# A change to a kernel

A Trainium2 kernel in Tile. Each change is traced through the code before it is run; then its result is given, and at the end why.

## The inputs

From the reference program:

~~~python
D_MODEL = 1024
BATCH = 1
SEQ = 512
DEPTH = 1
MEM_LEN = 256
EPS = 1e-6
BRANCH_WIDTH = 512
N_BRANCH = 3
A_WIDTH = BRANCH_WIDTH
A_HEADS = 8
A_HEAD_DIM = A_WIDTH // A_HEADS
A_CONV = 4
RG_C = 8.0
B_HEADS = 4
B_DK = BRANCH_WIDTH // B_HEADS
B_DV = BRANCH_WIDTH // B_HEADS
B_CONV = 4
B_CHUNK = 64
C_WIDTH = BRANCH_WIDTH
C_GROUP = 16
C_GROUPS = C_WIDTH // C_GROUP
C_STATE = 64
X_HEADS = 4
X_HEAD_DIM = D_MODEL // X_HEADS
D_FF = 3 * D_MODEL
FFN_CONV = 3
IN_SPLITS = (A_WIDTH, A_WIDTH,
             B_HEADS * B_DK, B_HEADS * B_DK,
             B_HEADS * B_DV, B_HEADS * B_DV,
             B_HEADS, B_HEADS,
             C_WIDTH,
             N_BRANCH * D_MODEL)
D_IN = sum(IN_SPLITS)
kernel_name = "hybrid_rglru_deltanet_s5_block"
~~~

The reference program's inputs, by name, type and shape:

~~~text
x: float32 [1, 512, 1024]
mem: float32 [1, 256, 1024]
mix_norm: float32 [1, 1024]
w_in: float32 [1, 1024, 6664]
b_gate: float32 [1, 3072]
a_conv_w: float32 [1, 4, 512]
a_conv_b: float32 [1, 512]
a_w_r: float32 [1, 8, 64, 64]
a_b_r: float32 [1, 512]
a_w_i: float32 [1, 8, 64, 64]
a_b_i: float32 [1, 512]
a_lam: float32 [1, 512]
b_conv_w: float32 [1, 4, 1536]
b_a_log: float32 [1, 4]
b_dt_bias: float32 [1, 4]
b_norm: float32 [1, 128]
c_lam_re: float32 [1, 32, 64]
c_lam_im: float32 [1, 32, 64]
c_log_dt: float32 [1, 32]
c_b_re: float32 [1, 32, 64, 16]
c_b_im: float32 [1, 32, 64, 16]
c_c_re: float32 [1, 32, 16, 64]
c_c_im: float32 [1, 32, 16, 64]
c_d: float32 [1, 512]
c_glu_w: float32 [1, 512, 512]
c_glu_b: float32 [1, 512]
w_branch: float32 [1, 3, 512, 1024]
w_out: float32 [1, 1024, 1024]
xa_norm: float32 [1, 1024]
mem_norm: float32 [1, 1024]
xa_w_q: float32 [1, 1024, 1024]
xa_w_kv: float32 [1, 1024, 2048]
xa_w_o: float32 [1, 1024, 1024]
ffn_norm: float32 [1, 1024]
ffn_w_up: float32 [1, 1024, 6144]
ffn_conv_w: float32 [1, 3, 6144]
ffn_conv_b: float32 [1, 6144]
ffn_w_down: float32 [1, 3072, 1024]
final_norm: float32 [1024]
~~~

## The kernel

This version passes the check below. Parts that the changes do not touch are left out, as marked.

~~~python
from contextlib import ExitStack
import numpy as np
import concourse.bass as bass
import concourse.tile as tile
from concourse import mybir
F32 = mybir.dt.float32
F32R = mybir.dt.float32r
AF = mybir.ActivationFunctionType
ALU = mybir.AluOpType
AX = mybir.AxisListType
EPS = 1e-6
GA_N = (1, 2, 0)
CH = 1.14
LV = 0.91
XW = 20.0
VW = 13.0
GW = 20.0
SPD = 30.0
NW = 24.0
MY = 8.0
RW = 9.69
IY = 2.0
VY = 2.41
RY = 2.6
M0 = 2.86
HY = 2.79
HRW = 7.0
TY = 2.0
NS, NP, WB = 17, 2, 4
WARM = 6
XA, GA, Q_, K_, V_, Z_ = 0, 4, 8, 12, 16, 20
def weight_order():
    o = [("uc", t) for t in range(4)]
    for b in (K_, Q_, V_):
        o += [("in", b + t) for t in range(4)]
        if b == Q_:
            o.insert(-3, ("ba",))
    for t in range(4):
        o += [("in", XA + t), ("in", GA + t)]
    for br in (0, 2, 1):
        gt = lambda mp: [("gate", br * 8 + 2 * mp), ("gate", br * 8 + 2 * mp + 1)]
        ahead = GA_N[br]
        first = [k for mp in range(ahead) for k in gt(mp)]
        if br == 1:
            o += [("wk", m) for m in range(8)]
            o += [("wv", c, kp) for c in range(2) for kp in range(4)]
            o += [("in", Z_ + t) for t in range(4)]
        o += first
        if br == 2:
            o += [("glu", 0), ("glu", 1)]
        for mp in range(4):
            o += (gt(mp) if mp >= ahead else []) + [("br", br, mp)]
# ... lines 53 to 63 left out
ORDER = weight_order()
class Layout:
    def __init__(self, items):
        self.off = {}
        n = 0
        for name, w in items:
            self.off[name] = (n, w)
            n += w
        self.n = n
PAR = Layout([
    ("g_mix", 8), ("g_xa", 8), ("g_mem", 8), ("g_ffn", 8), ("g_fin", 8),
    ("b_gate", 24), ("a_cw", 16), ("a_cb", 4), ("a_br", 4), ("a_bi", 4), ("a_lam", 4),
    ("b_cw", 48), ("b_alog", 4), ("b_dtb", 4), ("b_norm", 1),
# ... lines 77 to 79 left out
CST = Layout([("ident", 128), ("ones", 128), ("triu", 128), ("pm", 128), ("nm", 128),
              ("q32", 64)])
class Kern:
    def __init__(self, ctx, tc, ap):
        self.tc, self.nc, self.ap = tc, tc.nc, ap
        self.sd = tc.nc.sync
        p = lambda name, bufs=1, **k: ctx.enter_context(tc.tile_pool(name=name, bufs=bufs, **k))
        self.cpool = p("const")
        self.raw = p("raw", 3)
        self.whi = p("whi", WB)
        self.wlo = p("wlo", WB)
        self.slots = p("slots", NS)
# ... lines 92 to 101 left out
    def slot(self, name, dt=F32):
        return self.slots.tile([128, 2048], dt, tag="slot", name=name)
    def t512(self, name, dt=F32):
        return self.tmp.tile([128, 512], dt, tag="t", name=name)
    def psm(self, name):
        return self.ps.tile([128, 512], F32, tag="m", name=name)
    def psd(self, name):
        return self.pd.tile([128, 512], F32, tag="d", name=name)
    def par(self, name):
        o, w = PAR.off[name]
        return self.P[:, o:o + w]
    def cst(self, name):
        o, w = CST.off[name]
        return self.C[:, o:o + w]
    def act(self, out, in_, func=AF.Copy, **k):
        return self.nc.scalar.activation(out=out, in_=in_, func=func, **k)
    def tt(self, out, a, b, op, eng=None):
        return (eng or self.nc.vector).tensor_tensor(out=out, in0=a, in1=b, op=op)
    def ts(self, out, a, s1, s2=None, op0=ALU.mult, op1=None, eng=None):
        e = eng or self.nc.vector
        if op1 is None:
            return e.tensor_scalar(out=out, in0=a, scalar1=s1, scalar2=None, op0=op0)
        return e.tensor_scalar(out=out, in0=a, scalar1=s1, scalar2=s2, op0=op0, op1=op1)
    def stt(self, out, a, s, b, op0, op1):
        return self.nc.vector.scalar_tensor_tensor(out=out, in0=a, scalar=s, in1=b, op0=op0, op1=op1)
    def mm(self, out, lhsT, rhs, start, stop):
        return self.nc.tensor.matmul(out, lhsT=lhsT, rhs=rhs, start=start, stop=stop)
    def tr(self, out, in_):
        return self.nc.tensor.transpose(out, in_, self.cst("ident"))
    def start(self, g):
        e = [g, 0.0]
        self.gens.append(e)
        return e
    def pump(self, us):
        for e in list(self.gens):
            e[1] -= us
            while e[1] <= 0:
                try:
                    e[1] += next(e[0]) or 2.6
                except StopIteration:
                    self.gens.remove(e)
                    break
    def drain(self, e):
        while e in self.gens:
            self.pump(1.3)
    def mms(self, ps, ws, xs, first=True, last=True, pump=True):
        nk = len(ws)
        us = 0.216 * ps.shape[-1] / 512
        acc = 0.0
        for k in range(nk):
            for q, (l, r) in enumerate(self.passes(ws[k], xs[k])):
                self.mm(ps, l, r, first and k == 0 and q == 0, last and k == nk - 1 and q == 2)
            acc += 3 * us
            if pump and acc > 1.2:
                self.pump(acc)
# ... lines 157 to 159 left out
    def mms3(self, ps, w, e, x, first, last):
        p = self.passes([z[:, e * 128:(e + 1) * 128] for z in w], x)
        for q, (l, r) in enumerate(p):
            self.mm(ps, l, r, first and q == 0, last and q == 2)
    def w_dma(self, upto):
        while self.dma_i < min(upto, len(ORDER)):
            i = self.dma_i
            t = self.raw.tile([128, 1024], F32, tag="raw", name=f"raw{i}")
            self.nc.sync.dma_start(out=t, in_=self.ap["wts"][i])
            self.rawt[i] = t
            self.dma_i += 1
    def w_split(self, upto):
        while self.split_i < min(upto, len(ORDER)):
            i = self.split_i
            self.w_dma(i + 1)
            r = self.rawt.pop(i)
            h = self.whi.tile([128, 1024], F32R, tag="hi", name=f"whi{i}")
            l = self.wlo.tile([128, 1024], F32R, tag="lo", name=f"wlo{i}")
            self.act(h, r)
            self.tt(l, r, h, ALU.subtract)
            self.wt[i] = (h, l)
            self.split_i += 1
    def wnext(self, key, ahead=WB - 1):
        i = self.wi
        assert ORDER[i] == key, (ORDER[i], key)
        self.wi += 1
        self.w_split(i + 1 + ahead)
        self.w_dma(self.split_i + 2)
        return self.wt.pop(i)
    @staticmethod
    def passes(w, x):
        (wh, wl), (xh, xl) = w, x
        return [(wh, xh), (wh, xl), (wl, xh)]
    def group(self, keys, xs, n=512, late=1, pump=True, kouter=False):
# ... lines 194 to 205 left out
        return pss
    def split(self, hi, lo, src, scale=1.0):
        if isinstance(scale, float) and scale == 1.0:
            ins = self.act(hi, src)
            self.tt(lo, src, hi, ALU.subtract)
        else:
            ins = self.act(hi, src, scale=scale)
            self.stt(lo, src, scale, hi, ALU.mult, ALU.subtract)
        return ins
    def kx(self, name):
        t = [self.slot(f"{name}{i}") for i in range(2)]
        self.xs = t
        return [t[k // 4][:, (k % 4) * 512:(k % 4 + 1) * 512] for k in range(8)]
    def kslots(self, name, nk=8, n=512, dt=F32R):
        per = 2048 // n
        hs = [self.slot(f"{name}h{i}", dt) for i in range((nk + per - 1) // per)]
        ls = [self.slot(f"{name}l{i}", dt) for i in range((nk + per - 1) // per)]
        v = lambda s, k: s[k // per][:, (k % per) * n:(k % per + 1) * n]
        return [(v(hs, k), v(ls, k)) for k in range(nk)]
    def sumsq(self, acc, k, x, nk, n=512, apart=0, eng=None):
        s = acc if k == 0 else self.t512("sq")[:, :n]
        self.act(s, x, AF.Square)
        if k > 0 and k < nk - apart:
            self.tt(acc, acc, s, ALU.add, eng)
        return s
    def rstd(self, parts, n=512, bc=True, name="r", copy=True, pin=False):
        nt = n // 128
        ps = self.psd("ssp")
        for i, a in enumerate(parts):
            for t in range(nt):
                self.mm(ps[:, t:t + 1], a[:, t * 128:(t + 1) * 128], self.cst("ones")[:, 0:1],
                        i == 0 and t == 0, i == len(parts) - 1 and t == nt - 1)
        rt = self.small.tile([128, 4], F32, tag="rt", name="rt")
        self.act(rt[:, :nt], ps[:, :nt], AF.Sqrt, scale=1.0 / 1024, bias=self.eps)
        ins = self.nc.vector.reciprocal(out=rt[:, :nt], in_=rt[:, :nt])
        if pin:
            self.tc.keep_in_program_order(ins)
        if not bc:
            return rt, None
        return rt, self.bcast_rows(rt[:, :nt], name, copy)
    def bcast_rows(self, rt, name, copy=True):
# ... lines 247 to 255 left out
        rb = self.small.tile([128, 512], F32, tag="rb", name="rb", bufs=1)
        self.act(rb[:, :nt * 128], ps[:, :nt * 128])
        return rb
    def run(self):
        nc = self.nc
        cp = self.cpool
        self.P = cp.tile([128, PAR.n], F32, name="par")
        self.C = cp.tile([128, CST.n], F32, name="cst")
        x = self.kx("x")
        self.eps = cp.tile([128, 1], F32, name="eps")
        xin = self.ap["xT"]
        w01 = [self.raw.tile([128, 1024], F32, tag="raw", name=f"raw{i}") for i in range(2)]
# ... lines 268 to 284 left out
        for i in range(NP):
            t = cp.tile([128, 515], F32, name=f"pad{i}")
# ... lines 287 to 292 left out
        acc = self.t512("acc")
        hl = [(self.whi.tile([128, 1024], F32R, tag="hi", name=f"whi{i}"),
               self.wlo.tile([128, 1024], F32R, tag="lo", name=f"wlo{i}")) for i in range(2)]
# ... lines 296 to 323 left out
    def mixer(self, x, xg, rb, pss, par5):
# ... lines 325 to 328 left out
        self.mg = None
        self.uperm = self.slot("uperm")
        def s5_delta():
            yield from par5
            yield from self.s5()
            self.s5_done = True
# ... lines 335 to 345 left out
        def qkv_evac(ps, t, rb=None):
            dst, h = {K_: self.kraw, Q_: self.qraw, V_: self.vraw}[t // 4 * 4], t % 4
            a = self.t512("cv")
            w = t - Q_
            self.conv(ps, bcw[:, w * 4:w * 4 + 4], 4, None, a, rb)
            self.act(dst[:, h * 512:(h + 1) * 512], a, AF.Silu)
        for t in list(range(K_, K_ + 4)) + list(range(Q_, Q_ + 4)) + list(range(V_, V_ + 4)):
# ... lines 353 to 355 left out
            if t == K_ + 3:
                self.wg = [cp.tile([128, 256], F32, name=f"wg{i}") for i in range(2)]
                for i in range(2):
                    self.wg_dma(i)
            if t == Q_:
# ... lines 361 to 373 left out
                self.ba = cp.tile([128, 4, 8], F32, name="ba")
# ... lines 375 to 391 left out
        hbg = cp.tile([128, 24], F32, name="hbg")
# ... lines 393 to 395 left out
        def gates(br, mp):
            tg = []
            for j in range(2):
                m = 2 * mp + j
                ps = self.group([("gate", br * 8 + m)], h)[0]
                u = self.t512("gu")
                self.act(u, ps, AF.Tanh, scale=0.5, bias=hbg[:, br * 8 + m:br * 8 + m + 1])
                tg.append(u)
            return tg
        for br in (0, 2, 1):
# ... lines 406 to 431 left out
            for mp in range(4):
                tg = tgs[mp] if mp < len(tgs) else gates(br, mp)
                w = self.wnext(("br", br, mp))
                for j in range(2):
# ... lines 436 to 438 left out
                    if br == 0:
                        self.stt(mv(m), tg[j], 1.0, ps, ALU.add, ALU.mult)
                    else:
                        t = self.t512("pr")
                        self.stt(t, tg[j], 1.0, ps, ALU.add, ALU.mult)
                        self.stt(mv(m), t, 0.5 if br == 2 else 1.0, mv(m), ALU.mult, ALU.add)
                    if br == 1:
                        self.split(*msp[m], mv(m))
        self.x = self.kx("x1")
        self.residual("out", msp, 0.5, "g_xa", first=True)
        self.attention()
    def residual(self, key, xs, scale, gname, first=False):
        acc = self.t512("acc2")
        xg = None
        groups = [[0, 1]] + [[m] for m in range(2, 8)]
        for g in groups:
            pss = self.group([(key, m) for m in g], xs, pump=False)
            for m, ps in zip(g, pss):
                if first:
                    x0 = self.t512("x0")
                    self.nc.sync.dma_start(out=x0, in_=self.ap["xT"][:, m])
                else:
                    x0 = self.x[m]
                self.stt(self.x[m], ps, scale, x0, ALU.mult, ALU.add)
                if xg is None:
                    xg = self.kslots("xg")
                self.split(*xg[m], self.x[m], self.par(gname)[:, m:m + 1])
                self.sumsq(acc, m, self.x[m], 8)
        self.xg, self.acc = xg, acc
    def delta(self):
        nc = self.nc
        sm = lambda name, w, dt=F32: self.cpool.tile([128, w], dt, name=name)
        hv = lambda t, h: t[:, h * 512:(h + 1) * 512]
        un = lambda t, h, n: t[:, h * 512 + n * 128:h * 512 + n * 128 + 128]
        u4 = lambda t: t.rearrange("p (n c) -> p n c", n=4)
        ktok, vtok = self.slot("ktok"), self.vraw
        ss = sm("ss", 32)
        for ti, (src, dst) in enumerate(((self.kraw, ktok), (self.qraw, None), (self.vraw, vtok))):
            for h in range(4):
                ps = self.psd("trp")
# ... lines 479 to 490 left out
        self.act(ss, ss, AF.Sqrt, bias=self.eps)
        nc.vector.reciprocal(out=ss, in_=ss)
        rk = ss[:, 0:16]
        self.ts(rq, ss[:, 16:32], 128 ** -0.5)
# ... lines 495 to 502 left out
        keT, qeT, kdec = self.kraw, self.qraw, ktok
        nA, qk = self.slot("nA"), self.slot("qk")
        Rl, gt, kd = sm("Rl", 16), sm("gt", 16), sm("kd", 16)
        Rs = self.slot("R")
        self.sd.dma_start(out=Rs, in_=self.gcd.rearrange("u c -> (u c)").partition_broadcast(128))
        yield RW
        for h in range(4):
            R = E = hv(Rs, h)
            D, DT = self.t512("D"), self.t512("DT")
# ... lines 512 to 534 left out
        dA = self.dr.tile([16, 4, 32, 32], F32, name="dA")
        dX = self.dr.tile([2, 16, 4, 32, 16], F32, name="dX")
        av = nA.rearrange("p (u c) -> p u c", u=16)
        for b in range(4):
            self.sd.dma_start(out=dA[:, b].rearrange("u i j -> i u j"), in_=av[32 * b:32 * b + 32, :, 32 * b:32 * b + 32])
        nBX = self.slot("nBX")
        nB, X32, tm = nBX[:, :1024], nBX[:, 1024:1536], nBX[:, 1536:]
        for s in range(2):
            self.sd.dma_start(out=nB[64 * s:64 * s + 64], in_=dA.rearrange("u b i j -> (u b) (i j)"))
        self.gz(X32, 0.0)
        self.gz(X32[0:64, 0:256:17], 1.0)
        self.gz(X32[64:128, 256:512:17], 1.0)
        yield NW
        nc.vector.memset(nB[:, 0::33], 1.0)
        for h in range(4):
            self.tt(u4(hv(ktok, h)), u4(hv(ktok, h)), kd[:, h * 4:h * 4 + 4].unsqueeze(2).to_broadcast([128, 4, 128]), ALU.mult)
        b3 = nB.rearrange("p (i j) -> p i j", i=32)
        x3 = X32.rearrange("p (i j) -> p i j", i=32)
        for i in range(1, 32):
            nj, nc_ = (i, i) if i < 16 else (i + 1, 16)
            o = tm[:, :nj * nc_].rearrange("p (c j) -> p c j", c=nc_)
            self.tt(o, b3[:, i, :nj].unsqueeze(1).to_broadcast([128, nc_, nj]),
                    x3[:, :nj, :nc_].rearrange("p j c -> p c j"), ALU.mult)
            nc.vector.tensor_reduce(out=x3[:, i, :nc_], in_=o, axis=AX.X, op=ALU.add)
            if i % 3 == 0 or i > 16:
                yield IY
        self.sd.dma_start(out=dX.rearrange("s u b i j -> (s u b) (i j)"), in_=X32)
        while not self.br0_done:
            yield
        X = self.slot("X")
        self.gz(X, 0.0)
        xv = X.rearrange("p (u c) -> p u c", u=16)
        for b in range(4):
            for s in range(2):
                c = 32 * b + 16 * s
                nc.gpsimd.dma_start(out=xv[32 * b:32 * b + 32, :, c:c + 16], in_=dX[s, :, b].rearrange("u i j -> i u j"))
        Z = self.slot("Zi")
        self.gz(Z[:, :1])
        self.sub_done = True
        yield XW
        for h in range(4):
            nc.vector.transpose(hv(Z, h), hv(X, h))
        msk = self.cst("q32")
        u8 = lambda t: t.rearrange("p (u c) -> p u c", u=8)
        sec = lambda t: t.rearrange("p (k s c) -> p k s c", s=2, c=32)[:, :, 1, :]
        Qt = []
        for gi in range(2):
            ps = self.psd("Qp")
            for u in range(8):
                uu = gi * 8 + u
                self.mm(ps[:96, u * 64:(u + 1) * 64].rearrange("p (k c) -> p k c", c=32),
                        un(nA, uu // 4, uu % 4)[:, :96], sec(un(Z, uu // 4, uu % 4)), True, True)
            yield LV
            Q = self.t512("Qt")
            self.tt(u8(Q[:96]), u8(ps[:96]), msk[:96].unsqueeze(1).to_broadcast([96, 8, 64]), ALU.mult)
            Qt.append(Q)
        for gi in range(2):
            ps = self.psd("Zp")
            for u in range(8):
                uu = gi * 8 + u
                self.mm(ps[:96, u * 64:(u + 1) * 64], un(X, uu // 4, uu % 4)[:96, :96], Qt[gi][:96, u * 64:(u + 1) * 64], True, True)
            yield LV
            zs = Z[:96, gi * 1024:(gi + 1) * 1024].rearrange("p (u k s c) -> p u k s c", u=8, s=2, c=32)[:, :, :, 1, :]
            self.tt(zs, zs, ps[:96].rearrange("p (u k c) -> p u k c", u=8, c=32), ALU.add)
        lo, up = slice(0, 64), slice(64, 128)
        lo8 = lambda t, g: t[lo, g * 1024:(g + 1) * 1024].rearrange("p (u c) -> p u c", u=8)
        for gi in range(2):
            ps = self.psd("trx")
            for u in range(8):
                self.nc.tensor.transpose(ps[lo, u * 64:(u + 1) * 64], un(Z, 2 * gi + u // 4, u % 4)[lo, lo], self.cst("ident")[lo, lo])
            yield LV
            self.act(lo8(X, gi)[:, :, lo], u8(ps[lo]))
        Qt = []
        for gi in range(2):
# ... lines 609 to 613 left out
            Q = self.t512("Qt")
# ... lines 615 to 628 left out
        S = None
        vt = lambda n: vtok.rearrange("p (h n c) -> p h n c", h=4, n=4)[:, :, n, :]
        for n in range(4):
# ... lines 632 to 640 left out
            else:
                nc.vector.tensor_copy(r3, vt(n))
            pv = self.psd("vn")
            for h in range(4):
                self.mm(pv[:, h * 128:(h + 1) * 128], un(Z, h, n), r[:, h * 128:(h + 1) * 128], True, True)
            yield CH
            vn = self.t512("vnew")
            self.act(vn, pv)
            if n < 3:
                pS = self.psd("Sp")
# ... lines 651 to 660 left out
            if n < 3:
                Sn = self.t512("S")
                for h in range(4):
                    c = slice(h * 128, (h + 1) * 128)
                    if S is None:
                        nc.vector.tensor_copy(Sn[:, c], pS[:, c])
                    else:
                        self.stt(Sn[:, c], S[:, c], gt[:, h * 4 + n:h * 4 + n + 1], pS[:, c], ALU.mult, ALU.add)
                S = Sn
# ... lines 670 to 678 left out
        self.act(oss, oss, AF.Sqrt, scale=1.0 / 128, bias=self.eps)
        nc.vector.reciprocal(out=oss, in_=oss)
        self.tt(o3, o3, rqn, ALU.mult)
        while not self.z_done:
            yield
        yb = self.kslots("yb", 4)
        z3 = self.z.rearrange("p (h n c) -> p h n c", h=4, n=4)
        full = self.slot("ybf")
        for n in range(4):
            self.tt(ov(n), ov(n),
# ... lines 689 to 693 left out
            self.stt(full.rearrange("p (h n c) -> p h n c", h=4, n=4)[:, :, n, :],
                     ps.rearrange("p (h c) -> p h c", h=4), self.par("b_norm"), z3[:, :, n, :], ALU.mult, ALU.mult)
        for h in range(4):
            self.split(*yb[h], hv(full, h))
        self.yb = yb
    def gt(self, out, a, b, op):
        return self.pin(self.nc.gpsimd.tensor_tensor(out=out, in0=a, in1=b, op=op))
    def gs(self, out, a, s1, s2=None, op0=ALU.mult, op1=None):
        return self.pin(self.ts(out, a, s1, s2, op0, op1, eng=self.nc.gpsimd))
    def gz(self, out, v=0.0):
        return self.pin(self.nc.gpsimd.memset(out, v))
    def pin(self, ins):
        self.tc.keep_in_program_order(ins)
        return ins
    def exp(self, out, x, k, r, e):
        M = 12582912.0
# ... lines 710 to 725 left out
    def delta_gates(self):
        sm = lambda name, w: self.cpool.tile([128, w], F32, name=name)
# ... lines 728 to 772 left out
        self.gcd = self.dr.tile([16, 128], F32, name="gcd")
# ... lines 774 to 776 left out
    def wg_dma(self, i):
        self.sd.dma_start(out=self.wg[i % 2], in_=self.ap["wrg"][i])
# ... lines 779 to 806 left out
    def s5_params(self):
# ... lines 808 to 810 left out
        def sm(w):
            o = _o[0]
            _o[0] += w
            assert _o[0] <= 2048
            return s5p[:, o:o + w]
        self.s5P = self.cpool.tile([128, 304], F32, name="s5P")
        self.BC = self.slot("BC")
        lr, li, ld = self.par("lam_re"), self.par("lam_im"), self.par("log_dt")
        W = 32
        dt, x, th, k, r = (sm(W) for _ in range(5))
        rho, tnh, sn, hs, cs, ar1, t1, t2 = (sm(W) for _ in range(8))
        gt, gs = self.gt, self.gs
# ... lines 823 to 825 left out
        M = 12582912.0
# ... lines 827 to 848 left out
        AR, AI = sm(5 * W), sm(5 * W)
# ... lines 850 to 855 left out
        def cmul(outr, outi, xr, xi, yr, yi, n):
            v = lambda t: t[:, :n * W].rearrange("p (t g) -> p t g", t=n)
            b = lambda t: t.unsqueeze(1).to_broadcast([128, n, W])
            gt(v(T1), xr, b(yr), ALU.mult)
            gt(v(T2), xi, b(yi), ALU.mult)
            gt(outr, v(T1), v(T2), ALU.subtract)
            gt(v(T1), xr, b(yi), ALU.mult)
            gt(v(T2), xi, b(yr), ALU.mult)
            gt(outi, v(T1), v(T2), ALU.add)
# ... lines 865 to 881 left out
        FR, FI = sm(4 * W), sm(4 * W)
# ... lines 883 to 898 left out
        for rows, s in ((lo, 0), (up, 1)):
# ... lines 900 to 902 left out
            gs(c4[rows, 3], ev(a3[:, 4])[rows, s], 1.0)
            gs(pa[rows, 0], evt(a3)[rows, s], 1.0)
            gs(pa[rows, 1], evt(i3)[rows, s], -1.0)
            gs(pa[rows, 2], evt(a3)[rows, s], -1.0)
        for _ in range(3):
            gt(t1, sn, sn, ALU.mult)
# ... lines 909 to 917 left out
        gt(sn, sn, t1, ALU.mult)
        for rows, s in ((lo, 0), (up, 1)):
            for z, t in enumerate((cs, sn, rho)):
                gs(self.s5P[rows, 256 + 16 * z:272 + 16 * z], ev(t)[rows, s], 1.0)
    def s5_tables(self):
        gt, gs = self.gt, self.gs
        u_re, u_im, rho = (self.s5P[:, 256 + 16 * z:272 + 16 * z] for z in range(3))
        rot = self.slot("rot")
        C, S = (t.rearrange("p (q m) -> p q m", q=16) for t in (rot[:, :1024], rot[:, 1024:]))
        self.s5R = (C, S, rho)
        self.gz(C[:, :, 0], 1.0)
        self.gz(S[:, :, 0], 0.0)
        gs(C[:, :, 1], u_re, 1.0)
        gs(S[:, :, 1], u_im, 1.0)
        self.s5_double(1, 16, gt)
    def s5_double(self, n, top, tt):
        C, S, _ = self.s5R
        K1, K2 = (self.t512(z).rearrange("p (q m) -> p q m", q=16) for z in ("k1", "k2"))
        while n < top:
            w = min(n, 63 - n)
            a, b = slice(1, w + 1), slice(n + 1, n + w + 1)
            bc = lambda t: t[:, :, n:n + 1].to_broadcast([128, 16, w])
            k1, k2 = K1[:, :, :w], K2[:, :, :w]
            tt(k1, C[:, :, a], bc(C), ALU.mult)
            tt(k2, S[:, :, a], bc(S), ALU.mult)
            tt(C[:, :, b], k1, k2, ALU.subtract)
            tt(k1, C[:, :, a], bc(S), ALU.mult)
            tt(k2, S[:, :, a], bc(C), ALU.mult)
            tt(S[:, :, b], k1, k2, ALU.add)
            n += w
    def s5(self):
        nc = self.nc
        lo, up = slice(0, 64), slice(64, 128)
        Br, Bi, CC = (self.BC[:, i * 512:(i + 1) * 512] for i in range(3))
        Cr, Ci = (self.BC[:, 1536 + i * 256:1792 + i * 256].rearrange("p (q c) -> p q c", c=16) for i in range(2))
        ud = self.dr.tile([32, 16, 4, 128], F32, name="ud")
        for i in range(4):
# ... lines 955 to 957 left out
        self.act(CC[up], CC[up], scale=-1.0)
        yield VW
        Vt = self.slot("Vt0")
        G = self.s5G
        for e in range(4):
            g8 = slice(8 * e, 8 * e + 8)
            o, tv = (t.rearrange("p (g t c) -> p g t c", g=8, t=4) for t in (Vt[:, e * 512:(e + 1) * 512], self.t512("s5t")))
            pv = lambda p: p.rearrange("p (t g) -> p g t", t=4)[:, g8, ::-1].unsqueeze(3).to_broadcast([128, 8, 4, 16])
            mv = lambda m: m.rearrange("p (g c) -> p g c", g=32)[:, g8].unsqueeze(2).to_broadcast([128, 8, 4, 16])
            self.tt(o, pv(Q1), mv(Br), ALU.mult)
            self.tt(tv, pv(Q2), mv(Bi), ALU.mult)
            self.tt(o, o, tv, ALU.add)
            yield 2.6
            if e == 0:
                U = self.slot("U")
# ... lines 973 to 978 left out
        pa = self.s5P[:, 64:256].rearrange("p (k t q) -> p k t q", k=3, t=4)
        Ve, Wd = self.slot("Ve"), self.slot("Wd")
        ve, wd = (t.rearrange("p (i q n) -> p i q n", i=2, n=64) for t in (Ve, Wd))
        for e in range(5):
            if e < 4:
# ... lines 984 to 998 left out
            if e < 4:
                g4 = G[e // 2].rearrange("p (q i s k) -> p q i s k", q=8, i=2, s=2)[:, 4 * (e % 2):4 * (e % 2) + 4]
                p4 = ps.rearrange("p (q i k) -> p q i k", q=4, i=2)
                for s, rows in enumerate((lo, up)):
                    self.act(g4[rows, :, :, s], p4[rows])
            if e > 0:
                q4 = slice(4 * (e - 1), 4 * e)
                pn = [t.rearrange("p (q r n) -> p r q n", q=4, r=2) for t in pvs]
                for i in range(2):
                    self.act(ve[:, i, q4], pn[i][:, 0])
                ta, tb = (self.t512(n).rearrange("p (o q n) -> p o q n", o=2, q=4) for n in ("wa", "wb"))
                bc = lambda c: c.unsqueeze(3).to_broadcast([128, 2, 4, 64])
                b2 = lambda v: v.unsqueeze(1).to_broadcast([128, 2, 4, 64])
                self.tt(ta, bc(c4[:, :, 0, q4]), b2(ve[:, 0, q4]), ALU.mult)
                self.tt(tb, bc(c4[:, :, 1, q4]), b2(ve[:, 1, q4]), ALU.mult)
                self.tt(ta, ta, tb, ALU.add)
                for i in range(2):
                    self.tt(wd[:, i, q4], ta[:, i], pn[i][:, 1], ALU.add)
            yield VY
        F = [self.slot("F0"), self.slot("F1")]
        for t in F:
            self.gz(t, 0.0)
        kd = self.dr.tile([16, 32, 4, 16], F32, name="kd5")
        pk = self.psd("pk5")
        for q in range(16):
            self.mm(pk[:, q * 32:(q + 1) * 32], Vt[:, q * 128:(q + 1) * 128], CC[:, q * 32:(q + 1) * 32], True, True)
            if q % 2:
                yield 1.3
        ks = self.t512("ks")
        self.act(ks, pk)
        kv = kd.rearrange("c (q s) t d -> s c q t d", s=2)
        for s in range(2):
            for j in range(4):
                r0 = 64 * s + 16 * j
                self.sd.dma_start(out=kv[s, :, :, 3 - j],
                                  in_=ks[r0:r0 + 16].rearrange("c (q s d) -> c s q d", q=16, s=2)[:, s])
        f5 = [t.rearrange("p (q s t c) -> p s q t c", q=16, s=2, t=4) for t in F]
        for k, e in ((0, 0), (1, 0), (0, 1), (1, 1)):
            q8 = slice(8 * e, 8 * e + 8)
            ta, tb = (self.t512(n).rearrange("p (q t c) -> p q t c", q=8, t=4) for n in ("fa", "fb"))
            pv = lambda i: pa[:, i].rearrange("p t q -> p q t")[:, q8].unsqueeze(3).to_broadcast([128, 8, 4, 16])
            cv = lambda c: c[:, q8].unsqueeze(2).to_broadcast([128, 8, 4, 16])
            self.tt(ta, pv(k), cv(Cr), ALU.mult)
            self.tt(tb, pv(k + 1), cv(Ci), ALU.mult)
            for s, rows in enumerate((lo, up)):
                self.tt(f5[k][rows, s, q8], ta[rows], tb[rows], ALU.add)
            yield 2.6
        for n, top in ((16, 32), (32, 63)):
            self.s5_double(n, top, lambda *a: self.pin(self.tt(*a)))
            yield TY
        C, S, rho = self.s5R
        fl = lambda t: t.rearrange("p q m -> p (q m)")
        for e in range(4):
            q4 = slice(4 * e, 4 * e + 4)
            ta, tb, tg = (self.t512(n).rearrange("p (o q n) -> p o q n", o=2, q=4) for n in ("ra", "rb5", "rg5"))
            b2 = lambda t: t[:, q4].unsqueeze(1).to_broadcast([128, 2, 4, 64])
            D = self.t512("D5")[:, :256].rearrange("p (q m) -> p q m", q=4)
            self.gz(D[:, :, 0], 0.0)
            self.gs(D[:, :, 1:], rho[:, q4].unsqueeze(2).to_broadcast([128, 4, 63]), 1.0)
            w4, w4x = wd[:, :, q4], wd[:, ::-1, q4]
            self.tt(ta, b2(C), w4, ALU.mult)
            self.tt(tb, b2(S), w4x, ALU.mult)
            self.tt(wd[:, 0, q4], ta[:, 0], tb[:, 0], ALU.add)
            self.tt(wd[:, 1, q4], ta[:, 1], tb[:, 1], ALU.subtract)
            yield TY
            for o in range(2):
                nc.vector.tensor_tensor_scan(out=fl(tg[:, o]), data0=fl(D), data1=fl(wd[:, o, q4]),
                                             initial=0.0, op0=ALU.mult, op1=ALU.add)
            yield TY
            self.tt(ta, b2(C), tg, ALU.mult)
            self.tt(tb, b2(S), tg[:, ::-1], ALU.mult)
            self.tt(wd[:, 0, q4], ta[:, 0], tb[:, 0], ALU.subtract)
            self.tt(wd[:, 1, q4], ta[:, 1], tb[:, 1], ALU.add)
            yield TY
        T = self.slot("T")
        self.gz(T, 0.0)
        t5 = T.rearrange("p (q s t d) -> p s q t d", q=16, s=2, t=4)
        for s in range(2):
            for j in range(4):
                r0 = 64 * s + 16 * j
                self.sd.dma_start(out=t5[r0:r0 + 16, s, :, j:], in_=kv[s, :, :, 0:4 - j])
        yield HRW
        Y = T
        yd = self.dr.tile([32, 16, 4, 128], F32, name="yd")
        for e in range(4):
            q4 = slice(4 * e, 4 * e + 4)
            H = [self.t512(f"H{i}") for i in range(2)]
            h4 = [t.rearrange("p (q r n) -> p r q n", q=4, r=2) for t in H]
            ta, tb = (self.t512(n).rearrange("p (o q n) -> p o q n", o=2, q=4)[:, :, :, :63] for n in ("ha", "hb"))
            bc = lambda i: c4[:, :, i, q4].unsqueeze(3).to_broadcast([128, 2, 4, 63])
            b2 = lambda i: wd[:, i, q4, :63].unsqueeze(1).to_broadcast([128, 2, 4, 63])
            self.tt(ta, bc(0), b2(0), ALU.mult)
            self.tt(tb, bc(1), b2(1), ALU.mult)
            self.tt(ta, ta, tb, ALU.add)
            for o in range(2):
                self.gz(h4[o][:, 0, :, 0], 0.0)
                self.act(h4[o][:, 0, :, 1:], wd[:, o, q4, :63])
                self.act(h4[o][:, 1, :, 0], ve[:, o, q4, 0])
                self.tt(h4[o][:, 1, :, 1:], ta[:, o], ve[:, o, q4, 1:], ALU.add)
            yield HY
            ps = self.psd("py5")
            for u in range(4):
                c = slice((4 * e + u) * 128, (4 * e + u + 1) * 128)
                d = slice(u * 128, (u + 1) * 128)
                self.mm(ps[:, d], T[:, c], U[:, c], True, False)
                self.mm(ps[:, d], F[0][:, c], H[0][:, d], False, False)
                self.mm(ps[:, d], F[1][:, c], H[1][:, d], False, True)
# ... lines 1106 to 1108 left out
        for s in range(2):
            for j in range(4):
                r0 = 64 * s + 16 * j
                self.sd.dma_start(out=ydv[s, :, j], in_=Y[r0:r0 + 16].rearrange("c (q n) -> c q n", n=128))
        yp = self.slot("yp")
        yield 5
        us = []
# ... lines 1116 to 1121 left out
        yield 5
        self.ygs = self.kslots("ygs", 4)
        for i in range(4):
            c = slice(i * 512, (i + 1) * 512)
            self.stt(yp[:, c], us[i], self.par("c_d")[:, i:i + 1], yp[:, c], ALU.mult, ALU.add)
            self.act(yp[:, c], yp[:, c], AF.Gelu_apprx_tanh)
            self.split(*self.ygs[i], yp[:, c])
            yield 1.3
    def glu(self):
        hb = self.cpool.tile([128, 4], F32, name="hglu")
        self.gs(hb, self.par("glu_b"), 0.5)
        yc = self.kslots("yc", 4)
        for mp in range(2):
            w = self.wnext(("glu", mp))
            for j in range(2):
# ... lines 1137 to 1144 left out
                nj = lambda a: a.rearrange("p (n r j) -> p n r j", r=2, j=4)
                self.split(nj(yc[m][0]), nj(yc[m][1]), pn(t))
        self.yc = yc
    def mem_keys(self, mem):
        self.ks = self.kslots("ks", 8, 256)
        for m in range(8):
            ps = self.group([("wk", m)], self.mg, n=256)[0]
            self.drain(mem)
            t = self.t512("kt")[:, :256]
            self.tt(t, ps[:, :256], self.rbm[:, :256], ALU.mult)
            self.split(*self.ks[m], t)
    def mem_values(self):
        vs = [[self.slot(f"vs{a}{b}", F32R) for b in range(1)] for a in range(2)]
        vh, vl = self.vs = vs[0][0], vs[1][0]
        for c in range(2):
            pss = [self.psm("psv") for _ in range(2)]
            for kp in range(4):
                w = self.wnext(("wv", c, kp))
                for k2 in range(2):
                    k = kp * 2 + k2
                    a = [t[:, k2 * 512:(k2 + 1) * 512] for t in w]
                    for mt in range(2):
                        b = [t[:, mt * 128:(mt + 1) * 128] for t in self.mg[k]]
                        for q, (l, r) in enumerate(self.passes(b, a)):
                            self.mm(pss[mt], l, r, k == 0 and q == 0, k == 7 and q == 2)
                    self.pump(1.36)
            for mt in range(2):
                d = slice(mt * 1024 + c * 512, mt * 1024 + (c + 1) * 512)
                self.split(vh[:, d], vl[:, d], pss[mt], self.rtm[:, mt:mt + 1])
    def attention(self):
        nc = self.nc
        x1g, acc = self.xg, self.acc
        ks = self.ks
        vh, vl = self.vs
        rt, _ = self.rstd([acc], bc=False)
        sc16 = self.small.tile([128, 4], F32, tag="sc16", name="sc16")
        self.ts(sc16, rt, 1.0 / 16)
        qs, os_ = {}, {}
        nmx, sums = (self.cpool.tile([128, 16], F32, name=n) for n in ("nmx", "sums"))
        def two(name):
            t = self.slot(name, F32R)
            c = lambda i: t[:, i * 512:(i + 1) * 512]
            return [(c(0), c(1)), (c(2), c(3))]
        def head(h):
            pt = [self.psd(f"ptr{i}") for i in range(2)]
            probs = []
            for tp in range(2):
                ps = self.psd("sc")
                for t2 in range(2):
                    t = tp * 2 + t2
                    for k in range(2):
                        a = [z[:, t * 128:(t + 1) * 128] for z in qs[h][k]]
                        for q, (l, r) in enumerate(self.passes(a, ks[2 * h + k])):
                            self.mm(ps[:, t2 * 256:(t2 + 1) * 256], l, r, k == 0 and q == 0, k == 1 and q == 2)
                yield
                e = self.t512("prob")
                probs.append(e)
                i0 = h * 4 + tp * 2
                nc.vector.tensor_reduce(out=nmx[:, i0:i0 + 2], in_=ps.rearrange("p (t m) -> p t m", t=2), axis=AX.X, op=ALU.max)
                self.stt(nmx[:, i0:i0 + 2], nmx[:, i0:i0 + 2], -1.0, sc16[:, tp * 2:tp * 2 + 2], ALU.mult, ALU.mult)
                for t2 in range(2):
                    t = tp * 2 + t2
                    self.act(e[:, t2 * 256:(t2 + 1) * 256], ps[:, t2 * 256:(t2 + 1) * 256], AF.Exp,
                             scale=sc16[:, t:t + 1], bias=nmx[:, i0 + t2:i0 + t2 + 1],
                             accum_out=sums[:, i0 + t2:i0 + t2 + 1])
                nc.vector.reciprocal(out=sums[:, i0:i0 + 2], in_=sums[:, i0:i0 + 2])
                self.tt(e.rearrange("p (t m) -> p t m", t=2), e.rearrange("p (t m) -> p t m", t=2),
                        sums[:, i0:i0 + 2].unsqueeze(2).to_broadcast([128, 2, 256]), ALU.mult)
            yield
            for tp in range(2):
                for t2 in range(2):
                    t = tp * 2 + t2
                    for mt in range(2):
                        self.tr(pt[mt][:, t * 128:(t + 1) * 128], probs[tp][:, t2 * 256 + mt * 128:t2 * 256 + (mt + 1) * 128])
            yield
            pp = []
            for mt in range(2):
                hi, lo = self.t512("ph", F32R), self.t512("pl", F32R)
                self.split(hi, lo, pt[mt])
                pp.append((hi, lo))
            yield
            os_[h] = two("os")
            for d in range(2):
                ps = self.psd("pv")
                for mt in range(2):
                    o = mt * 1024 + h * 256 + d * 128
                    a = [z[:, o:o + 128] for z in (vh, vl)]
                    for q, (l, r) in enumerate(self.passes(a, pp[mt])):
                        self.mm(ps, l, r, mt == 0 and q == 0, mt == 1 and q == 2)
                yield
                self.split(*os_[h][d], ps)
        for h in range(4):
            keys = [("wq", 2 * h), ("wq", 2 * h + 1)]
            pss = self.group(keys, x1g, late=2) if h == 0 else [self.group([k], x1g)[0] for k in keys]
            qs[h] = two("qs")
            for d in range(2):
                self.split(*qs[h][d], pss[d])
            self.start(head(h))
        while self.gens:
# ... lines 1244 to 1246 left out
    def ffn(self):
        nc = self.nc
        xg, acc = self.xg, self.acc
        fw, fb = self.par("f_cw"), self.par("f_cb")
        for half in range(2):
            act = self.kslots("act", 12)
            for i in range(12 * half, 12 * half + 12):
                if i == 0:
                    pss = self.group([("up", 0), ("up", 24)], xg, pump=False)
                    _, self.rb = self.rstd([acc])
                else:
                    pss = [self.group([("up", t)], xg, pump=False)[0] for t in (i, 24 + i)]
# ... lines 1259 to 1264 left out
                self.tt(uu[0], uu[0], uu[1], ALU.mult)
                self.split(*act[i - 12 * half], uu[0])
            if half == 0:
                for mp in range(4):
# ... lines 1269 to 1292 left out
        def products(th, order):
            for m, k in order:
                self.mms3(v(th, m), ws[k], m, [t[:, half[th]] for t in act[9 + k]],
                          k == 0 and m % 2 == 0, k == 2 and m % 2 == 1)
        def add(th, ms):
            parts = [accs[th]]
            for m in ms:
                xm = self.x[m][:, half[th]]
                self.tt(xm, v(th, m), xm, ALU.add)
                s = self.sumsq(accs[th], m, xm, 8, 256, apart=1 + th, eng=nc.gpsimd)
                if m >= 7 - th:
                    parts.append(s)
                self.act(xm, xm, scale=self.par("g_fin")[:, m:m + 1])
            return parts
        def out(th, rb, ms, pin=False):
            for m, n in ms:
                xm = self.xs[m // 4].rearrange("p (m n) -> p m n", m=4)[:, m % 4:m % 4 + n, half[th]]
                ins = self.tt(xm, xm, rb.unsqueeze(1).to_broadcast([128, n, 256]), ALU.mult)
                if pin:
                    self.tc.keep_in_program_order(ins)
                nc.sync.dma_start(out=self.ap["out"][:, m:m + n, half[th]], in_=xm)
        dummy = self.small.tile([128, 4], F32, tag="rt", name="dummy")
        self.tc.keep_in_program_order(self.act(dummy[:, :1], self.eps, AF.Sqrt))
        products(0, [(m, k) for k in range(3) for m in range(8)])
        parts = add(0, range(8))
        products(1, [(m, k) for m in range(4) for k in range(3)])
        add(1, range(4))
        banks[1] += [self.psm("psdn") for _ in range(2)]
        _, rb0 = self.rstd(parts, n=256, copy=False)
        out(0, rb0, ((0, 2), (2, 2), (4, 2)))
        products(1, [(m, k) for m in range(4, 8) for k in range(3)])
        rt, _ = self.rstd(add(1, range(4, 8)), n=256, bc=False, pin=True)
        rb1 = self.bcast_rows(rt[:, :2], "r", copy=False)
        out(0, rb0, ((6, 2),), True)
        out(1, rb1, ((0, 1), (1, 1), (2, 2), (4, 2), (6, 2)))
    def mem_prep(self):
        nc = self.nc
        while not self.sub_done:
            yield
        yield M0
        mg = self.kslots("mg", 8, 256)
        acc = self.t512("macc")[:, :256]
        mt = self.slot("mem")
        nc.scalar.dma_start(out=mt, in_=self.ap["memT"])
        yield MY
        for k in range(0, 8, 2):
            yield 1.0
            for j in range(2):
                xk = mt[:, (k + j) * 256:(k + j + 1) * 256]
                ins = self.split(*mg[k + j], xk, self.par("g_mem")[:, k + j:k + j + 1])
                if k + j == 0:
                    self.tc.keep_in_program_order(ins)
                self.sumsq(acc, k + j, xk, 8, 256)
        self.mg = mg
        rt, _ = self.rstd([acc], n=256, bc=False)
        yield RY
        rb = self.bcast_rows(rt[:, :2], "rm")
        self.rtm = self.cpool.tile([128, 2], F32, name="rtm")
        self.rbm = self.cpool.tile([128, 256], F32, name="rbm")
        nc.vector.tensor_copy(self.rtm, rt[:, :2])
        nc.vector.tensor_copy(self.rbm, rb[:, :256])
def body(tc, ap):
    with ExitStack() as ctx:
        Kern(ctx, tc, ap).run()
def tiles_of(inputs):
    f = lambda a: np.ascontiguousarray(a, dtype=np.float32)
    w_in, w_br, w_glu = inputs["w_in"][0], inputs["w_branch"][0], inputs["c_glu_w"][0]
    kv, up, dn = inputs["xa_w_kv"][0], inputs["ffn_w_up"][0], inputs["ffn_w_down"][0]
    def lt(w, c0, k0=0, nk=8):
        return w[k0 * 128:(k0 + nk) * 128, c0:c0 + 128].reshape(nk, 128, 128).transpose(1, 0, 2)
    out = np.empty((len(ORDER), 128, 1024), np.float32)
    for i, key in enumerate(ORDER):
        t, o = key[0], out[i]
        if t == "in":
            o.reshape(128, 8, 128)[:] = lt(w_in, key[1] * 128)
        elif t == "uc":
            o.reshape(128, 8, 128)[:] = lt(w_in, 3080 + key[1] * 128)
        elif t == "ba":
            o[:] = 0.0
            for j in (0, 8):
                o.reshape(128, 8, 128)[:, :, j:j + 8] = w_in[:, 3072:3080].reshape(8, 128, 8).transpose(1, 0, 2)
        elif t == "gate":
            o.reshape(128, 8, 128)[:] = lt(w_in, 3592 + key[1] * 128)
        elif t in ("br", "glu"):
            w = w_br[key[1]] if t == "br" else w_glu
            for j in range(2):
                o.reshape(128, 2, 4, 128)[:, j] = lt(w, (2 * key[-1] + j) * 128, nk=4)
        elif t == "wk":
            o.reshape(128, 8, 128)[:] = lt(kv, key[1] * 128)
# ... lines 1382 to 1404 left out
    def put(name, a):
        o, w = CST.off[name]
        c[:, o:o + w] = a
# ... lines 1408 to 1416 left out
def host_arrays(inputs):
    inputs = {k: np.asarray(v) for k, v in inputs.items()}
    par = np.zeros((128, PAR.n), np.float32)
    def put(name, a):
        o, w = PAR.off[name]
        par[:, o:o + w] = np.asarray(a).reshape(128, w)
    ch = lambda v: v.reshape(-1, 128).T
    tap = lambda w: w.T.reshape(-1, 128, w.shape[0]).transpose(1, 0, 2)
    put("g_mix", ch(inputs["mix_norm"][0]))
    put("g_xa", ch(inputs["xa_norm"][0]))
    put("g_mem", ch(inputs["mem_norm"][0]))
    put("g_ffn", ch(inputs["ffn_norm"][0]))
    put("g_fin", ch(inputs["final_norm"]))
# ... lines 1430 to 1436 left out
    put("b_alog", np.tile(inputs["b_a_log"][0], (128, 1)))
    put("b_dtb", np.tile(inputs["b_dt_bias"][0], (128, 1)))
# ... lines 1439 to 1443 left out
    put("lam_re", np.tile(inputs["c_lam_re"][0].T, (2, 1)))
    put("lam_im", np.tile(inputs["c_lam_im"][0].T, (2, 1)))
    put("log_dt", np.tile(inputs["c_log_dt"][0], (128, 1)))
    wrg = np.zeros((128, 2, 4, 128), np.float32)
    for j, w in enumerate((inputs["a_w_r"][0], inputs["a_w_i"][0])):
        for h in range(8):
            s = slice((h % 2) * 64, (h % 2) * 64 + 64)
            wrg[s, j, h // 2, s] = w[h]
    two = lambda a: np.tile(a.reshape(64, 512), (2, 1))
# ... lines 1453 to 1457 left out
    return {
        "wts": tiles_of(inputs),
        "xT": tr(inputs["x"][0]),
        "memT": tr(inputs["mem"][0]).reshape(128, 2048),
        "par": par,
        "cst": constants(),
        "wrg": np.ascontiguousarray(wrg.transpose(2, 0, 1, 3)).reshape(4, 128, 256),
        "bc": np.ascontiguousarray(bc),
    }
def kernel(**inputs):
    import concourse.bacc as _bacc
    from concourse.bass_utils import run_bass_kernel_spmd as _run
    arrays = host_arrays(inputs)
    nc = _bacc.Bacc("TRN2", target_bir_lowering=False, num_devices=1, dynamic_dma_scratch_size=4096)
    ap = {n: nc.dram_tensor(n, a.shape, F32, kind="ExternalInput").ap() for n, a in arrays.items()}
    ap["out"] = nc.dram_tensor("out", (128, 8, 512), F32, kind="ExternalOutput").ap()
    with tile.TileContext(nc, schedule_with_timeline_sim=True) as tc:
        body(tc, ap)
    r = _run(nc, [arrays], core_ids=[0])
    o = r.results[0]["out"]
    return np.ascontiguousarray(o.transpose(1, 0, 2).reshape(1024, 512).T).reshape(1, 512, 1024)
~~~

## The check

Each version is built for the chip and then run in the instruction-level simulator with its race detector on. The run must end, and the outputs must be finite and agree with the reference within bounds. A version can fail by a data race, a semaphore race, a deadlock, NaN or inf, wrong values, a read of memory that it has not written, or a refusal by the build. The simulator fills memory that was never written with NaN and refuses most reads of bytes that still belong to an earlier tile. Tile gives a tile its slot at its first write; tiles of one tag take their slots in the order in which the code first writes them, while other ready work may be reordered; a deadlock over slots is found when the kernel is built.

## Change 1, to the kernel above

~~~diff
--- before.py
+++ after.py
@@ -13,7 +13,7 @@
 CH = 1.14
 LV = 0.91
 XW = 20.0
-VW = 13.0
+VW = 16.0
 GW = 20.0
 SPD = 30.0
 NW = 24.0
@@ -569,7 +569,6 @@
                 c = 32 * b + 16 * s
                 nc.gpsimd.dma_start(out=xv[32 * b:32 * b + 32, :, c:c + 16], in_=dX[s, :, b].rearrange("u i j -> i u j"))
         Z = self.slot("Zi")
-        self.gz(Z[:, :1])
         self.sub_done = True
         yield XW
         for h in range(4):
@@ -1038,10 +1037,10 @@
             ta, tb = (self.t512(n).rearrange("p (q t c) -> p q t c", q=8, t=4) for n in ("fa", "fb"))
             pv = lambda i: pa[:, i].rearrange("p t q -> p q t")[:, q8].unsqueeze(3).to_broadcast([128, 8, 4, 16])
             cv = lambda c: c[:, q8].unsqueeze(2).to_broadcast([128, 8, 4, 16])
-            self.tt(ta, pv(k), cv(Cr), ALU.mult)
-            self.tt(tb, pv(k + 1), cv(Ci), ALU.mult)
+            self.gt(ta, pv(k), cv(Cr), ALU.mult)
+            self.gt(tb, pv(k + 1), cv(Ci), ALU.mult)
             for s, rows in enumerate((lo, up)):
-                self.tt(f5[k][rows, s, q8], ta[rows], tb[rows], ALU.add)
+                self.gt(f5[k][rows, s, q8], ta[rows], tb[rows], ALU.add)
             yield 2.6
         for n, top in ((16, 32), (32, 63)):
             self.s5_double(n, top, lambda *a: self.pin(self.tt(*a)))
@@ -1050,7 +1049,7 @@
         fl = lambda t: t.rearrange("p q m -> p (q m)")
         for e in range(4):
             q4 = slice(4 * e, 4 * e + 4)
-            ta, tb, tg = (self.t512(n).rearrange("p (o q n) -> p o q n", o=2, q=4) for n in ("ra", "rb5", "rg5"))
+            ta, tb = (self.t512(n).rearrange("p (o q n) -> p o q n", o=2, q=4) for n in ("ra", "rb5"))
             b2 = lambda t: t[:, q4].unsqueeze(1).to_broadcast([128, 2, 4, 64])
             D = self.t512("D5")[:, :256].rearrange("p (q m) -> p q m", q=4)
             self.gz(D[:, :, 0], 0.0)
@@ -1062,11 +1061,11 @@
             self.tt(wd[:, 1, q4], ta[:, 1], tb[:, 1], ALU.subtract)
             yield TY
             for o in range(2):
-                nc.vector.tensor_tensor_scan(out=fl(tg[:, o]), data0=fl(D), data1=fl(wd[:, o, q4]),
+                nc.vector.tensor_tensor_scan(out=fl(ta[:, o]), data0=fl(D), data1=fl(wd[:, o, q4]),
                                              initial=0.0, op0=ALU.mult, op1=ALU.add)
             yield TY
-            self.tt(ta, b2(C), tg, ALU.mult)
-            self.tt(tb, b2(S), tg[:, ::-1], ALU.mult)
+            self.tt(tb, b2(S), ta[:, ::-1], ALU.mult)
+            self.tt(ta, b2(C), ta, ALU.mult)
             self.tt(wd[:, 0, q4], ta[:, 0], tb[:, 0], ALU.subtract)
             self.tt(wd[:, 1, q4], ta[:, 1], tb[:, 1], ALU.add)
             yield TY
@@ -1329,20 +1328,21 @@
         nc = self.nc
         while not self.sub_done:
             yield
-        yield M0
-        mg = self.kslots("mg", 8, 256)
+        sl = [self.slot(f"mg{i}", F32R) for i in range(2)]
+        mg = [tuple(sl[k // 4][:, (2 * (k % 4) + z) * 256:(2 * (k % 4) + z + 1) * 256] for z in range(2)) for k in range(8)]
         acc = self.t512("macc")[:, :256]
-        mt = self.slot("mem")
-        nc.scalar.dma_start(out=mt, in_=self.ap["memT"])
+        ms = [self.t512("mem") for _ in range(4)]
+        for i, m in enumerate(ms):
+            nc.scalar.dma_start(out=m, in_=self.ap["memT"][:, i * 512:(i + 1) * 512])
         yield MY
-        for k in range(0, 8, 2):
-            yield 1.0
-            for j in range(2):
-                xk = mt[:, (k + j) * 256:(k + j + 1) * 256]
-                ins = self.split(*mg[k + j], xk, self.par("g_mem")[:, k + j:k + j + 1])
-                if k + j == 0:
-                    self.tc.keep_in_program_order(ins)
-                self.sumsq(acc, k + j, xk, 8, 256)
+        for k in range(8):
+            xk = ms[k // 2][:, k % 2 * 256:(k % 2 + 1) * 256]
+            ins = self.split(*mg[k], xk, self.par("g_mem")[:, k:k + 1])
+            if k == 0:
+                self.tc.keep_in_program_order(ins)
+            self.sumsq(acc, k, xk, 8, 256)
+            if k % 2:
+                yield 1.0
         self.mg = mg
         rt, _ = self.rstd([acc], n=256, bc=False)
         yield RY
~~~

### Trace

1. The hunks in order.
 - `VW` goes from 13.0 to 16.0. It is yielded once in `s5`, after the `CC[up]` scaling.
 - `delta` loses `self.gz(Z[:, :1])`, a pinned GpSimd write into a "slot" tile.
 - The F0/F1 loop in `s5` moves four `tt` calls per trip from VectorE to pinned GpSimd `gt`. It touches "t" tiles fa and fb, `s5P`, `BC` and F.
 - The e-loop drops the "t" tile rg5. The scan writes `ta`, and the two products after it swap order.
 - `mem_prep` drops `yield M0`, lays mg out in two hand-made "slot" tiles, replaces the "slot" tile `mem` by four "t" tiles, issues four ACT DMAs, and moves `yield 1.0` to the end of each pair.

2. `VW`. Does a longer figure let a read pass its data? The yield only feeds `pump`, where `e[1] += next(e[0]) or 2.6`. It decides where in the code later instructions are emitted. Semaphores come from the tracked accesses, so the value orders nothing by itself. The interleaving does shift, which matters for tile lifetimes (step 9).

3. The removed memset. Who writes Z before its first read? `nc.vector.transpose(hv(Z, h), hv(X, h))` for h = 0, 1, 2, 3 writes columns 0:512, 512:1024, 1024:1536 and 1536:2048, on 128 partitions. The first reader is `sec(un(Z, uu // 4, uu % 4))`, after that loop. Column 0 is thus covered by h = 0, and no NaN remains.
 The memset's other effect was to take the slot before `yield XW`. Now Z takes it at h = 0's transpose, about 20 µs of pumped work later. Z's lifetime only shortens in code order. The waits that left with the memset were a slot wait on GpSimd; the transpose now carries that wait on VectorE, beside its wait on the X DMAs.

4. Slot pressure. At the old position mem_prep held mg and mem: `kslots("mg", 8, 256)` has per = 8, hence one h and one l tile, plus mem, three slots. Now it holds two. Each mg tile is first written after `yield MY`, as before. Could Z, now written after mg, find nothing free out of NS = 17? Between those writes the set of holders is the old set minus mem, with Z arriving later, so tile for tile the total is no larger. Shifting VW moves s5's tiles later in the code, so U, Ve, Wd, F and T may overlap other slot tiles differently. The caller in `mixer` is partly left out, so that overlap cannot be counted exactly; the freed slot is a margin of one.

5. GpSimd operands. PSUM is forbidden there. `pa` is `self.s5P[:, 64:256]`, Cr and Ci are columns of `BC`, fa and fb come from the SBUF tmp tag, and F from slots. All are SBUF.
 Shapes: `pv(k)` is [128, 8, 4, 16] and `cv(Cr)` is [128, 8, 4, 16], with `ta` the same. For s = 0 and s = 1, `f5[k][rows, s, q8]` is [64, 8, 4, 16], matching `ta[rows]`, with every operand on the same rows. Trip (0,0) uses pa 0 and 1; trip (1,0) uses pa 1 and 2; last (1,1) again 1 and 2 with q 8:16. The arithmetic is unchanged.

6. Neighbours of those instructions. F is zeroed by `self.gz(t, 0.0)` on GpSimd just before. Consecutive Pool instructions are no barrier across Q7 cores, but each core owns its 16 partitions, and rows 0:64 and 64:128 are served by the same cores in memset, multiply and add. Tile tracks the dependency as well. Readers of F are the matmuls in the last loop, a cross-engine read that receives a wait.
 Does pinning close a cycle? Each `gt` depends on instructions earlier in code (BC's load, s5P from `s5_params`). Program order on GpSimd adds edges only from earlier to later code, so by itself it forms no ring.

7. The scan. `ta` is first written by `b2(C)*w4`, then read by the `wd` add and the `wd` subtract, then overwritten by the scan at `fl(ta[:, o])`, [128, 256]. Its inputs are D and wd, so input and output do not alias. Both o = 0 and o = 1 are filled.
 Then `tb = b2(S) * ta[:, ::-1]` is taken before `ta` is overwritten. Could the old order have spoiled it? In the new text the reversed read comes first, and the write to `ta` waits behind it. `self.tt(ta, b2(C), ta, ...)` has input and output at identical addresses; tensor_tensor has no 2-port split, so each element is read before its own write. The later wd lines see C·g and S·g reversed, the old values.

8. mem_prep layout. For k = 0 the hi is sl[0] 0:256 and lo 256:512. For k = 3 it is 1536:1792 and 1792:2048. For k = 4 it is sl[1] 0:256; k = 7 ends at 2048. No overlap exists, and dtype is F32R as before. Consumers take `self.mg[k]` as a pair and slice `t[:, mt * 128:...]`, at most 256, which fits.
 Data: ms[i] holds memT columns 512i to 512i+512. k = 0 reads ms[0] 0:256, k = 5 reads ms[2] 256:512 (1280:1536), and k = 7 reads ms[3] 256:512 (1792:2048). Right.
 `self.mg = mg` must be set before `mem_keys` uses it: the delay was 2.86 + 8 + 4 and is 8 + 4, so it is set no later after `sub_done`. `sumsq` for k = 0 writes acc; k = 1..7 add.

9. The "t" tag. macc and four mem tiles are live across MY = 8, so five stand where one stood. The mem tiles retire in pairs of k. Others may hold in the meantime, the gu tiles of `gates` among them; s5's e-loop holds ra, rb5, D5 (now three, was four). Delta sits in `yield XW` = 20, longer than the 12 µs of mem's work, so its Qt pair mostly comes after. A sum near 14 or 15 is conceivable when all meet. Would that exceed the tag's bufs, giving a deadlock at build? The count is in `__init__`, left out, so the printed lines neither close nor prove it. The ordering of the ACT DMAs brings no cycle of its own.

10. Space. No pool constant changes and no new const tile appears, so the footprint is constant.

11. Weighing. Values, coverage and engine legality all hold. The riskiest new access is the in-place `ta` after the scan, closed by placing the reversed read `self.tt(tb, b2(S), ta[:, ::-1], ALU.mult)` first. The remaining exposure is a slot deadlock in the "t" tag from four extra long-lived tiles, possible but not shown. The forecast is that this version passes.

Verdict before the run: it passes the check (chance of passing: 70 in 100).

### Result

The version deadlocked.

~~~text
DeadlockException: Deadlock detected!
Tile Zi_3150 (needed by I-3347, InstStreamTranspose from kernel.py::575) is waiting for a slot of tag 'slot' of pool 'slots' (bufs=17); all of that tag's slots are held by X_3140, hh0_433, hh1_434, hl0_435, hl1_436, kraw_469, ksh0_3246, ksl0_3247, ktok_1290, macc0_1855, macc1_1856, mg0_3166, mg1_3167, nA_2417, qk_2418, qraw_470, vraw_471.
Tile ps_wk_3580 (needed by I-3587, InstMatmult from kernel.py::128) is waiting for a slot of tag 'm' of pool 'psm' (bufs=4); all of that tag's slots are held by ps_wk_3328, ps_wk_3387, ps_wk_3453, ps_wk_3519.
Tile whi61_3624 (needed by I-3626, InstActivation from kernel.py::117) is waiting for a slot of tag 'hi' of pool 'whi' (bufs=4); all of that tag's slots are held by whi57_3388, whi58_3454, whi59_3520, whi60_3581.
Tile raw64_3695 (needed by I-3696, InstDMACopy from kernel.py::168) is waiting for a slot of tag 'raw' of pool 'raw' (bufs=3); all of that tag's slots are held by raw61_3524, raw62_3585, raw63_3628.
If the tiles on a line above must be live at the same time, raise bufs= for their tag or give some of them another tag.
  line 1474, in kernel: with tile.TileContext(nc, schedule_with_timeline_sim=True) as tc:
~~~

## Trying a fix

The first line is the root: Zi_3150, first written by the transpose I-3347, finds all 17 slots held. They are X, four of hh/hl, kraw, qraw, vraw, ktok, nA, qk, two macc, mg0 and mg1, plus ksh0 and ksl0. The change deleted `self.gz(Z[:, :1])`, so Z takes its slot after `yield XW`, and `mem_keys` fills the last two first. X and nA cannot retire before Z exists, and ks lives until attention. The `m`, `hi` and `raw` lines follow, likely because a later `kt` stands behind delta's `Qt`, which needs Z. Z must again claim its slot before mg and ks; with it first, ksl0 is the one that waits, and X or nA can free a slot. Retuning `XW` would rest on timing alone.

~~~diff
--- before.py
+++ after.py
@@ -570,4 +570,5 @@
                 nc.gpsimd.dma_start(out=xv[32 * b:32 * b + 32, :, c:c + 16], in_=dX[s, :, b].rearrange("u i j -> i u j"))
         Z = self.slot("Zi")
+        self.gz(Z[:, :1])
         self.sub_done = True
         yield XW
~~~

Before Z there are 13 of the listed holders; Z makes 14, mg0 and mg1 16, ksh0 17. Only ksl0 then waits, and delta's Z work can go on to free X and nA without it. The transposes overwrite the memset column. The risk is the "t" tag: `kt` tiles wait for ksl0, likely one more than in the passing kernel since `M0` is gone, and the tag's bufs are not printed. Passing is the likelier outcome. Chance of passing: 77 in 100.

The patched version passed the check.

The run confirms that the restored memset cures the deadlock for the check, not run on a chip. The `kt` account and `M0` risk are guesses, untested.

"before mg and ks" asks too much: after mg, Z would be sixteenth, still ahead of ks. "Only ksl0 then waits" holds at most for the tiles in the message: `mem_values` later claims two further slots, and whether these wait is not shown. Given up: removing the memset and Z's later claim. The check passed with no other edit.

## Why change 1 failed

The deciding rule is the check's: a tile takes its slot at its first write, in code order within its tag. Before the change, the one-column memset made that claim ahead of `self.sub_done = True`, the flag for which mem_prep waits. Its value never mattered, since the transposes overwrite it; it protected the order, so that a late `ks` tile could wait while `delta` went on and released its own.

On a chip. The build stops while the instructions are being ordered, so no program exists and nothing reaches a chip.

The trace in hindsight. Step 4 went wrong. It concluded from mg and mem that "tile for tile the total is no larger", with "a margin of one". It named s5's tiles as a possible overlap, but did not ask which slot tiles the main code could first write between the old memset and the transpose. The printed `mem_keys` answers that: it writes two tiles of the tag once `self.drain(mem)` ends. mem_prep's yields after `sub_done`, 8 + 4 + 2.6, are shorter than `XW` = 20, so ks could well come first.

Step 3 saw that Z takes its slot later, but treated that as harmless because "Z's lifetime only shortens". A later claim also gives up Z's place in the queue.

Step 6 holds a false claim that did not decide this run: the Q7 cores are counted from the operand's start partition, so rows 64:128 are served by other cores in the add than in the memset and the multiply, and the order there rests on a wait.

Step 9 counts macc as live across `MY`, but its first write is the first `sumsq`, after that yield. It suspected the "t" tag with an underived "14 or 15". The message has no line for that tag, and the patched version keeps the four `mem` tiles there. Step 11 then called that tag the remaining exposure and so left out the "slot" tag, where the deadlock arose.

To carry over. When a tile's first write is removed or moved later, list every tile of that tag that the code first writes between the old first write and the new one. If all slots can then be held, check whether some holder can be released without the tile that now waits.
